# One conditioned transformer layer: HGRN, paged block-sparse attention, gated feed-forward

A Trainium2 kernel in raw Bass, and a series of changes to it. Each change is traced through the code, then its result is given.

The kernel runs one layer for a 256-token prompt and eight 4-token samples, with norm gains and shifts computed from a conditioning vector. SP streams weight tiles into a four-slot ring. ACT copies each tile to a rounded high part in `w_hi`, a subtraction leaves the low part in `w_lo`, and PE multiplies with both parts; each buffer has two parities. Counting semaphores order every step: `w_landed` for the loads, `hi_split` and `lo_split` for two halves per tile, and `w_used` for PE's release of a parity. In the opening section DVE squares the input into `sq`, Pool folds it, PE sums it into PSUM bank 7, ACT takes the root into `rs`, and DVE inverts it and forms `h32` in `normed`, while the first four modulation groups pass from PE through ACT's `arow` and PE's `turn_ada` to DVE's `mod_add`.

## The inputs

The reference program's inputs, by name, type and shape:

~~~text
x_prompt: float32 [1, 256, 1024]
x_sample: float32 [8, 4, 1024]
c_prompt: float32 [1, 1024]
c_sample: float32 [8, 1024]
state_hgrn: float32 [1, 8, 4, 128, 128]
cache_k: float32 [1, 160, 128, 8, 64]
cache_v: float32 [1, 160, 128, 8, 64]
page_table: int32 [8, 16]
hg_lb: float32 [2, 512]
w_ada: float32 [1, 1024, 6144]
b_ada: float32 [1, 6144]
g_pre1: float32 [1, 1024]
g_post1: float32 [1, 1024]
w_in: float32 [1, 1024, 5632]
g_onorm: float32 [1, 128]
w_proj_a: float32 [1, 512, 1024]
w_proj_b: float32 [1, 512, 1024]
w_out: float32 [1, 1024, 1024]
g_pre2: float32 [1, 1024]
g_post2: float32 [1, 1024]
w_gu: float32 [1, 1024, 5632]
w_down: float32 [1, 2816, 1024]
~~~

## The kernel

This version passes the check below. Parts that the changes do not touch are left out, as marked.

~~~python
from contextlib import ExitStack
import numpy as np
import concourse.bass as bass
from concourse import mybir
F32 = mybir.dt.float32
F32R = mybir.dt.float32r
I32 = mybir.dt.int32
U8 = mybir.dt.uint8
ALU = mybir.AluOpType
ACT = mybir.ActivationFunctionType
AX = mybir.AxisListType.X
P = 128
D = 1024
DT = D // P
TP = 256
NSEQ, TS = 8, 4
TSA = NSEQ * TS
T = TP + TSA
CC = 1 + NSEQ
HH, DK = 4, 128
AH, DH = 8, 64
PAIRS = AH // 2
PAST, PAGE = 2048, 128
NPG = PAST // PAGE
MB = 256
NB = PAST // MB
TOPK = 3
DFF = 2816
EPS = 1e-6
NEG = -1.0e30
INW = 5632
PT_ = INW // P
HQ, HF, HI, HG, AQ, AK, AV, UA, UB = 0, 4, 8, 12, 16, 20, 24, 28, 36
NSLOT = 4
BK = 4
BC = 512
SW = (NPG + 1) * 32
WQ = 17 * P
LEVELS = [64, 32, 16, 8, 4, 2, 1]
R_ADA, R_PRE1, R_POST1, R_PRE2, R_POST2, R_LB, R_ON, R_ALL = 0, 48, 56, 64, 72, 80, 88, 89
def constants():
    p = np.arange(P)
    c = {}
    c["ident"] = np.eye(P)
    c["foldc"] = np.zeros((P, CC))
    for i in range(2 * CC):
        c["foldc"][i, i % CC] = 1
    c["ones"] = np.ones((P, P))
    c["eps"] = np.full((P, 1), EPS)
    c["fold"] = (p[:, None] % 32 == p[None, :] % 32).astype(float)
    swap = np.zeros((P, P))
    swap[p ^ 32, p] = 1
# ... lines 53 to 56 left out
    pos = np.concatenate([np.arange(TP), np.tile(PAST + np.arange(TS), NSEQ)]).astype(np.float32)
# ... lines 58 to 64 left out
    c["carry"] = np.tile(start, (P, 1))
# ... lines 66 to 73 left out
    c["tie"] = np.tile(tie.reshape(1, -1), (P, 1))
# ... lines 75 to 83 left out
def level_masks():
    s, t = np.arange(P)[:, None], np.arange(P)[None, :]
    lv = [(s // (2 * m) == t // (2 * m)) & (s % (2 * m) < m) & (t % (2 * m) >= m) for m in LEVELS]
    return np.stack(lv + [s == t], 1).astype(np.int32)
def build(nc, inp, out):
    _, at = constants()
    NCONST = max(e for _, e in at.values())
    FIRST = at["eps"][1]
    base = (nc.sbuf_base + 31) // 32 * 32
    place = {}
    def sb(name, shape, dt=F32, over=None, off=0):
        nonlocal base
        size = int(np.prod(shape[1:])) * (1 if dt == U8 else 4)
# ... lines 97 to 105 left out
    def C(name, rows=P):
        a, e = at[name]
        return const[0:rows, a:e]
# ... lines 109 to 131 left out
    TB = T * 4
    w_hi = sb("w_hi", [P, 2, BK, BC], F32R, "split_area")
    w_lo = sb("w_lo", [P, 2, BK, BC], F32R, "split_area", 2 * BK * BC * 4)
    KT = sb("KT", [P, 2, 4, 512], F32, "split_area")
# ... lines 136 to 150 left out
    S = sb("S", [P, NSEQ, SW], F32, "s_area")
# ... lines 152 to 180 left out
    ps = nc.alloc_psum_tensor("ps", [P, 8, 512], F32)
    made = {}
    def sem(name):
        if name not in made:
            made[name] = nc.alloc_semaphore(name)
        return made[name]
    def over(ap, axis, n):
        a = ap.unsqueeze(axis)
        shape = list(a.shape)
        shape[axis] = n
        return a.broadcast_to(shape)
    ident, ones, fold = C("ident"), C("ones"), C("fold")
    pools = {k: inp[k] for k in ("cache_k", "cache_v")}
    NA = 46
    SAMP = slice(TP, T)
    YB = (0, 2, 5)
    A_ORDER = [("ada", g) for g in range(4)] + [("in", 0)]
    for i in range(7):
        A_ORDER += [("ada", 4 + i), ("in", 1 + i)]
    A_ORDER += [("ada", 11), ("in", 8), ("in", 9), ("in", 10)]
    KV_SLOT = [(NA + j) % NSLOT for j in range(4)]
    B0 = NA + 64
    def w_src(name, row, col, rows=BK * P, width=BC):
        return inp[name][0, bass.ds(row, rows), bass.ds(col, width)].rearrange("(k p) n -> p k n", p=P)
    def slot4(s):
        return ring[:, s, :].rearrange("p (k n) -> p k n", n=BC)
    def load_pages(queue, pool, b, j, which, landed):
        for q in which:
            pg = queue.value_load(pgt[0:1, bass.ds(b * NPG + (4 * j + q), 1)], min_val=0, max_val=pools[pool].shape[1] - 1)
            queue.dma_start(ring[:, KV_SLOT[j], q * 512:(q + 1) * 512], pools[pool][0, bass.ds(pg, 1), :, :].rearrange("o p n -> p (o n)"))\
                .then_inc(sem(f"{landed}{j}"), 16)
    block = nc.Block()
    with block:
        @block.sync
        def _(sp):
            sp.dma_start(crow[0:1, :], inp["c_prompt"]).then_inc(sem("c_landed"), 16)
            sp.dma_start(crow[1:CC, :], inp["c_sample"]).then_inc(sem("c_landed"), 16)
            n = 0
            for kind, g in A_ORDER[:5]:
                for k in range(2):
                    if n == 2:
                        sp.dma_start(xtok[:, 0:2, :], inp["x_prompt"][0].rearrange("(t p) d -> p t d", p=P)).then_inc(sem("x_landed"), 16)
                        sp.dma_start(xtok[0:TSA, 2, :], inp["x_sample"].rearrange("b t d -> (b t) d")).then_inc(sem("x_landed"), 16)
                    if n >= NSLOT:
                        sp.wait_ge(sem("lo_split"), 2 * (n - NSLOT + 1))
                    sp.dma_start(slot4(n % NSLOT), w_src("w_" + kind, k * BK * P, g * BC)).then_inc(sem(f"w_landed{n % NSLOT}"), 16)
                    n += 1
            with sp.Fori(0, 7) as i:
                for j, (kind, g0, k) in enumerate([("ada", 4, 0), ("ada", 4, 1), ("in", 1, 0), ("in", 1, 1)]):
                    s = (n + j) % NSLOT
                    sp.wait_ge(sem("lo_split"), i * 8 + 2 * (n + j - NSLOT + 1))
                    sp.dma_start(slot4(s), w_src("w_" + kind, k * BK * P, (i + g0) * BC)).then_inc(sem(f"w_landed{s}"), 16)
            n += 28
            for kind, g in A_ORDER[19:]:
                for k in range(2):
                    sp.wait_ge(sem("lo_split"), 2 * (n - NSLOT + 1))
                    sp.dma_start(slot4(n % NSLOT), w_src("w_" + kind, k * BK * P, g * BC)).then_inc(sem(f"w_landed{n % NSLOT}"), 16)
                    n += 1
            assert n == NA
            sp.wait_ge(sem("table_landed"), 16)
            for j in range(4):
                sp.wait_ge(sem("lo_split"), 2 * (NA - NSLOT + j + 1))
                load_pages(sp, "cache_k", 0, j, range(3), "k_landed")
            with sp.Fori(1, NSEQ) as b:
# ... lines 245 to 251 left out
            for g in range(4):
                sp.dma_start(S0[:, 2 * g:2 * g + 2], inp["state_hgrn"][0, 2 * g:2 * g + 2].rearrange("b h d e -> d b h e")).then_inc(sem("s0_landed"), 16)
            with sp.Fori(1, NSEQ) as b:
                for j in range(4):
# ... lines 256 to 258 left out
            for cg in range(2):
                for name in ("w_proj_a", "w_proj_b"):
                    sp.wait_ge(sem("value_slots"), n - NSLOT - (NA + 32) + 1)
                    sp.dma_start(slot4(n % NSLOT), w_src(name, 0, cg * BC)).then_inc(sem(f"w_landed{n % NSLOT}"), 16)
                    n += 1
            for cg in range(2):
                for k in range(2):
                    sp.wait_ge(sem("lo_split"), 2 * (n - NSLOT - 64 + 1))
                    sp.dma_start(slot4(n % NSLOT), w_src("w_out", k * BK * P, cg * BC)).then_inc(sem(f"w_landed{n % NSLOT}"), 16)
                    n += 1
            def load_gu(n_of, s, g, k):
                sp.wait_ge(sem("lo_split"), n_of * 2)
                for half in range(2):
                    sp.dma_start(slot4(s)[:, :, half * 256:(half + 1) * 256], w_src("w_gu", k * BK * P, half * DFF + g * 256, width=256))\
                        .then_inc(sem(f"gu_landed{s}"), 16)
# ... lines 274 to 280 left out
            for cg in range(2):
                for c in range(6):
                    rows = min(BK, DFF // P - BK * c)
                    sp.wait_ge(sem("lo_split"), 2 * (n - NSLOT - 64 + 1))
                    sp.dma_start(slot4(n % NSLOT)[:, 0:rows, :], w_src("w_down", c * BK * P, cg * BC, rows=rows * P))\
                        .then_inc(sem(f"w_landed{n % NSLOT}"), 16)
# ... lines 287 to 297 left out
        def _(pool):
            pool.dma_start(prow[R_ADA:R_ADA + 48, :], inp["b_ada"].rearrange("o (r n) -> (o r) n", n=P)).then_inc(sem("par_landed"), 16)
            for r, name in ((R_PRE1, "g_pre1"), (R_POST1, "g_post1"), (R_PRE2, "g_pre2"), (R_POST2, "g_post2")):
                pool.dma_start(prow[r:r + 8, :], inp[name].rearrange("o (r n) -> (o r) n", n=P)).then_inc(sem("par_landed"), 16)
            pool.dma_start(prow[R_LB:R_LB + 8, :], inp["hg_lb"].rearrange("o (r n) -> (o r) n", n=P)).then_inc(sem("par_landed"), 16)
            pool.dma_start(prow[R_ON:R_ON + 1, :], inp["g_onorm"]).then_inc(sem("par_landed"), 16)
            pool.dma_start(pgt[:, :], inp["page_table"].rearrange("(o a) b -> o (a b)", o=1)).then_inc(sem("table_landed"), 16)
            pool.dma_start(const[:, FIRST:], inp["const"][:, FIRST:]).then_inc(sem("const1_landed"), 16)
            pool.dma_start(lvl_i[:, :, :], inp["lvl"]).then_inc(sem("lvl_landed"), 16)
            def h_lower(time):
                for k in range(DT):
                    pool.wait_ge(sem("h_hi"), time * DT + k + 1)
                    pool.tensor_tensor(h_lo[:, k, :], h32[:, k, :], h_hi[:, k, :].bitcast(F32), ALU.subtract).then_inc(sem("h_lo"), 1)
            pool.wait_ge(sem("x_sq"), 1)
            for i, n in enumerate((4, 2, 1)):
                if i:
                    pool.wait_ge(sem("x_folded"), i)
                pool.tensor_tensor(sq[:, 0:n, :], sq[:, 0:n, :], sq[:, n:2 * n, :], ALU.add).then_inc(sem("x_folded"), 1)
            pool.wait_ge(sem("lo_split"), 16)
            for half in range(2):
                pool.wait_ge(sem("hi_split"), 16 + half + 1)
                k = slice(half * 2, half * 2 + 2)
                pool.tensor_tensor(w_lo[:, 0, k, :], slot4(0)[:, k, :], w_hi[:, 0, k, :].bitcast(F32), ALU.subtract).then_inc(sem("lo_split"), 1)
            h_lower(0)
            pool.wait_ge(sem("lvl_landed"), 16)
            pool.tensor_copy(lvl[:, :, :], lvl_i[:, :, :]).then_inc(sem("lvl_ready"), 1)
            pool.wait_ge(sem("lvl_ready"), 1)
            pool.wait_ge(sem("mod_rows_turned"), 12)
            pool.memset(Wq[:, :, :], 0.0).then_inc(sem("wq_zero"), 1)
            pool.wait_ge(sem("wq_zero"), 1)
            pool.wait_ge(sem("v_tok"), 1)
            pool.dma_start(out["v_prompt"][0, 0].rearrange("(t p) h d -> p t (h d)", p=P), vtok[:, 0:2, :]).then_inc(sem("v_stored"), 16)
            pool.dma_start(out["v_sample"][0].rearrange("b t h d -> (b t) (h d)"), vtok[0:TSA, 2, :]).then_inc(sem("v_stored"), 16)
            def queries(b, levels=0):
                if b >= 2:
                    pool.wait_ge(sem("kt_used"), 4 * (b - 1))
                for a in range(4):
                    rows = slice(32 * a, 32 * a + 32)
                    step = 2 * P + TS
                    dst = Wq[rows, b % 2, a * 32:a * 32 + AH * step].rearrange("p (h x) -> p h x", x=step)[:, :, 0:2 * P]
# ... lines 338 to 345 left out
            def diff(li):
# ... lines 347 to 353 left out
                pool.tensor_tensor(xv[:, :, :, m:2 * m], bv[:, :, :, m:2 * m], mid, ALU.subtract)
                pool.tensor_tensor(xv[:, :, :, 0:m], mid, bv[:, :, :, 0:m], ALU.subtract).then_inc(sem("lv_diff"), 1)
            def scale_level(li):
                m, x = LEVELS[li], hx[li % 2]
# ... lines 358 to 385 left out
                    load_pages(pool, "cache_v", b, j, [3], "v3_landed")
            pool.wait_ge(sem("v_stored"), 32)
            pool.wait_ge(sem("k_stored"), 32)
            h_lower(1)
        @block.scalar
        def _(act):
            step = [0]
            def link(ins):
                step[0] += 1
                ins.then_inc(sem("act_step"), 1)
                act.wait_ge(sem("act_step"), step[0])
            act.dma_start(const[:, 0:FIRST], inp["const"][:, 0:FIRST]).then_inc(sem("const0_landed"), 16)
            act.wait_ge(sem("rows_turned"), 1)
            link(act.activation(cs[:, :, :], ps[:, 7, 0:DT * CC].rearrange("p (k c) -> p k c", c=CC), ACT.Silu))
            act.activation(cst[:, :, 0:CC], cs[:, :, :], ACT.Copy).then_inc(sem("c_hi"), 1)
            def hi(w, landed, s, count, par, rows=BK):
                act.wait_ge(sem(f"{landed}{s}"), count)
                for half in range(2):
                    if not isinstance(w, int) or w >= 2:
                        act.wait_ge(sem("w_used"), w * 2 + (half - 3))
                    k = slice(half * rows // 2, (half + 1) * rows // 2)
                    act.activation(w_hi[:, par, k, :], slot4(s)[:, k, :], ACT.Copy).then_inc(sem("hi_split"), 1)
            def hi_a(n):
                hi(n, "w_landed", n % NSLOT, 16 * (n // NSLOT + 1), n % 2)
            def evac_ada(g, w):
                act.wait_ge(sem("w_used"), w * 2 + 2)
                if not isinstance(g, int) or g >= 1:
                    act.wait_ge(sem("mod_rows_turned"), g)
                act.activation(arow[:, :], ps[0:2 * CC, 4, :], ACT.Copy).then_inc(sem("ada_rows"), 1)
            def evac_in(g, w):
                for j in range(4):
                    if j < 3:
                        act.wait_ge(sem("tile_done"), g * 3 + (j + 1))
                    else:
                        act.wait_ge(sem("w_used"), w * 2 + 2)
                    act.activation(proj[:, bass.ds(g * 4 + j, 1), :], ps[:, j:j + 1, 0:T], ACT.Copy).then_inc(sem("tile_out"), 1)
            def h_upper(time):
                for k in range(DT):
                    act.wait_ge(sem("h_ready"), time * DT + k + 1)
                    act.activation(h_hi[:, k, :], h32[:, k, :], ACT.Copy).then_inc(sem("h_hi"), 1)
            hi_a(0)
            hi_a(1)
            for k in range(0, DT, 2):
                act.wait_ge(sem("x_turned"), k + 2)
                act.activation(xT[:, k:k + 2, :], ps[:, k % 4:k % 4 + 2, 0:T], ACT.Copy).then_inc(sem("x_ready"), 1)
            act.wait_ge(sem("rows_turned"), 2)
            act.activation(cols[:, :], ps[:, 6, 0:R_ALL], ACT.Copy).then_inc(sem("cols_ready"), 1)
            for g in range(1, 4):
                hi_a(2 * g)
                evac_ada(g - 1, 2 * g - 1)
                hi_a(2 * g + 1)
                if g == 2:
                    act.wait_ge(sem("x_sum"), 1)
                    act.wait_ge(sem("const0_landed"), 16)
                    act.activation(rs[:, :], ps[:, 7, 0:T], ACT.Sqrt, scale=1.0 / D, bias=C("eps")).then_inc(sem("root"), 1)
            hi_a(8)
            evac_ada(3, 7)
            h_upper(0)
            hi_a(9)
            with act.Fori(0, 7) as i:
                hi(i * 4 + 10, "w_landed", 2, i * 16 + 48, 0)
                evac_in(i, i * 4 + 9)
                hi(i * 4 + 11, "w_landed", 3, i * 16 + 48, 1)
                hi(i * 4 + 12, "w_landed", 0, i * 16 + 64, 0)
                evac_ada(i + 4, i * 4 + 11)
                hi(i * 4 + 13, "w_landed", 1, i * 16 + 64, 1)
            act.wait_ge(sem("lb_arg"), 1)
            act.activation(lbt[:, 1:3, :], lbt[:, 1:3, :], ACT.Exp).then_inc(sem("lb_exp"), 1)
            hi_a(38)
# ... lines 455 to 462 left out
            def keys(b, *blocks):
                for j in blocks:
                    if b == 0:
                        act.wait_ge(sem("lo_split"), 2 * (NA - NSLOT + j + 1))
                    else:
                        act.wait_ge(sem("key_slots"), 4 * b + j - 3)
                    load_pages(act, "cache_k", b, j, [3], "k_landed")
# ... lines 470 to 498 left out
            def scores(b):
                act.wait_ge(sem("kt_used"), 4 * (b + 1))
                act.activation(S[:, b, 0:512], ps[:, b % 2, :], ACT.Copy).then_inc(sem("scores_out"), 1)
            def level_exp(li):
                r = TP if LEVELS[li] > 2 else T
                act.wait_ge(sem("lv_diff"), li + 1)
                act.activation(hx[li % 2][:, :, 0:r], hx[li % 2][:, :, 0:r], ACT.Exp).then_inc(sem("lv_exp"), 1)
# ... lines 506 to 529 left out
            def value_pages(b, *blocks):
                for j in blocks:
                    if b == 0:
                        act.wait_ge(sem("key_slots"), 4 * NSEQ - 3 + j)
                    else:
                        act.wait_ge(sem("value_slots"), 4 * b + j - 3)
                    load_pages(act, "cache_v", b, j, [2], "v_landed")
# ... lines 537 to 542 left out
            for b in range(NSEQ):
                act.wait_ge(sem("s_chosen"), b + 1)
                act.activation(S[:, b, :], S[:, b, :], ACT.Exp, bias=stat[:, 304 + b:305 + b], accum_out=stat[:, 320 + b:321 + b]).then_inc(sem("s_exp"), 1)
            value_pages(1, 0, 1, 2, 3)
            value_pages(2, 0, 1, 2)
# ... lines 548 to 555 left out
            for t in range(2):
                act.activation(hx[1][:, :, t * P:(t + 1) * P], ps[:, 4 + t, :].rearrange("p (h d) -> p h d", h=HH), ACT.Sqrt, scale=1.0 / DK, bias=C("eps"))
            act.activation(hx[1][:, :, SAMP], ps[:, 6, 0:HH * TSA].rearrange("p (h d) -> p h d", h=HH), ACT.Sqrt, scale=1.0 / DK, bias=C("eps")).then_inc(sem("o_root"), 1)
            value_pages(3, 1, 2)
            act.wait_ge(sem("state_p"), 1)
            act.dma_start(out["state_p"][0, 0].rearrange("h d e -> d h e"), Sfin[:, :, :]).then_inc(sem("st_stored"), 16)
            def pa_pair(a):
                act.wait_ge(sem("pv_done"), 2 * a + 2)
                act.activation(proj[:, AQ + a, 0:TP], ps[:, 7, 0:TP], ACT.Copy).then_inc(sem("ob_p"), 1)
# ... lines 565 to 586 left out
            def hi_b(w, rows=BK):
                n = w + 64
                s = n % NSLOT
                before = (NA + NSLOT - 1 - s) // NSLOT + (2 if w >= 76 else 0)
                hi(w, "w_landed", s, 16 * (before + (n - (B0 if w < 76 else 76 + 64)) // NSLOT + 1), w % 2, rows)
            act.wait_ge(sem("oa_ready"), HH)
            hi_b(46)
            act.wait_ge(sem("st_stored"), 16)
            act.wait_ge(sem("ob_p"), PAIRS)
            act.wait_ge(sem("ob_s"), 2)
            act.activation(ob_hi[:, :, :], proj[:, AQ:AQ + 4, :], ACT.Copy).then_inc(sem("oab_hi"), 1)
            def m_split(cg):
                act.wait_ge(sem("merged"), cg + 1)
                act.activation(m_hi[:, 4 * cg:4 * cg + 4, :], proj[:, UA + 4 * cg:UA + 4 * cg + 4, :], ACT.Copy).then_inc(sem("m_hi"), 1)
            def y_evac(cg):
                for j in range(4 * cg, 4 * cg + 4):
                    if j % 4 < 3:
                        act.wait_ge(sem("y1_done"), 3 * cg + j % 4 + 1)
                    else:
                        act.wait_ge(sem("w_used"), 104 + 4 * cg)
                    act.activation(proj[:, j, :], ps[:, j % 4, 0:T], ACT.Copy).then_inc(sem("y1_out"), 1)
# ... lines 608 to 623 left out
            act.wait_ge(sem("y1_sum"), 1)
            act.activation(rs[:, :], ps[:, 4, 0:T], ACT.Sqrt, scale=1.0 / D, bias=C("eps")).then_inc(sem("root"), 1)
            for k in range(DT):
                act.wait_ge(sem("x1_ready"), k + 1)
                act.activation(sq[:, k, :], xT[:, k, :], ACT.Square).then_inc(sem("x1_sq"), 1)
            act.wait_ge(sem("x1_sum"), 1)
            act.activation(rs[:, :], ps[:, 5, 0:T], ACT.Sqrt, scale=1.0 / D, bias=C("eps")).then_inc(sem("root"), 1)
            h_upper(1)
            def gates(g, base):
                act.wait_ge(sem("gu_done"), g * 3 + 2)
                act.wait_ge(sem("fu_ready"), g + 1)
                act.activation(fa[:, :, :], ps[:, base:base + 2, 0:T], ACT.Silu).then_inc(sem("silu_done"), 1)
            def f_split(g):
                act.wait_ge(sem("fu_ready"), g + 2)
                act.activation(f_hi[:, bass.ds(g * 2, 2), :], fu[:, :, :], ACT.Copy).then_inc(sem("f_hi"), 1)
# ... lines 639 to 648 left out
            def hi_d(i):
                hi_b(76 + i, 2 if i % 6 == 5 else BK)
            def y2_evac(cg):
                for j in range(4):
                    if j < 3:
                        act.wait_ge(sem("y2_done"), 3 * cg + j + 1)
                    else:
                        act.wait_ge(sem("w_used"), 164 + 12 * cg)
                    act.activation(y2[:, 4 * cg + j, :], ps[:, 4 * (1 - cg) + j, 0:T], ACT.Copy).then_inc(sem("y2_out"), 1)
# ... lines 658 to 667 left out
            act.wait_ge(sem("y2_sum"), 1)
            act.activation(rs[:, :], ps[:, 4, 0:T], ACT.Sqrt, scale=1.0 / D, bias=C("eps")).then_inc(sem("root"), 1)
            for half in range(2):
                act.wait_ge(sem("y_turned"), half + 1)
# ... lines 672 to 674 left out
        def _(dve):
            step = [0]
            def link(ins):
                step[0] += 1
                ins.then_inc(sem("dve_step"), 1)
                dve.wait_ge(sem("dve_step"), step[0])
            def lo(w, s, par, rows=BK):
                for half in range(2):
                    dve.wait_ge(sem("hi_split"), w * 2 + (half + 1))
                    k = slice(half * rows // 2, (half + 1) * rows // 2)
                    dve.tensor_tensor(w_lo[:, par, k, :], slot4(s)[:, k, :], w_hi[:, par, k, :].bitcast(F32), ALU.subtract).then_inc(sem("lo_split"), 1)
            def lo_a(n):
                lo(n, n % NSLOT, n % 2)
            def mod_add(g):
                dve.wait_ge(sem("mod_rows_turned"), g + 1)
                dve.tensor_tensor(modT[:, bass.ds(g * 4, 4), :], ps[:, 5, 0:4 * CC].rearrange("p (k c) -> p k c", c=CC),
                                  over(cols[:, bass.ds(g * 4 + R_ADA, 4)], 2, CC), ALU.add).then_inc(sem("mod_ready"), 1)
            def mark(ins):
                step[0] += 1
                ins.then_inc(sem("dve_step"), 1)
                return step[0]
            def need(n):
                dve.wait_ge(sem("dve_step"), n)
            def normed(dst, src, tmp, g, s, root, done):
                sv = lambda x: x[:, :, SAMP].rearrange("p k (b t) -> p k b t", t=TS)
                link(dve.tensor_tensor(sv(tmp), sv(src), over(g[:, :, 1:CC], 3, TS), ALU.mult))
                if root is None:
                    dve.wait_ge(sem("rs_ready"), 1)
                else:
                    dve.wait_ge(sem("root"), root)
                    link(dve.reciprocal(rs[:, :], rs[:, :]))
                link(dve.tensor_tensor(tmp[:, :, SAMP], tmp[:, :, SAMP], over(rs[:, SAMP], 1, DT), ALU.mult))
                at = mark(dve.tensor_tensor(sv(dst), sv(tmp), sv(dst) if s is None else over(s[:, :, 1:CC], 3, TS), ALU.add))
                t = [mark(dve.tensor_tensor(tmp[:, 0, 0:TP], src[:, 0, 0:TP], rs[:, 0:TP], ALU.mult))]
                for k in range(DT):
                    if k + 1 < DT:
                        t.append(mark(dve.tensor_tensor(tmp[:, k + 1, 0:TP], src[:, k + 1, 0:TP], rs[:, 0:TP], ALU.mult)))
                    need(t[k])
                    if s is None:
                        ins = dve.scalar_tensor_tensor(dst[:, k, 0:TP], tmp[:, k, 0:TP], g[:, k, 0:1], dst[:, k, 0:TP], ALU.mult, ALU.add)
                    else:
                        ins = dve.tensor_scalar(dst[:, k, 0:TP], tmp[:, k, 0:TP], g[:, k, 0:1], s[:, k, 0:1], ALU.mult, ALU.add)
                    ins.then_inc(sem(done), 1)
            def part(k):
                return modT[:, 8 * k:8 * k + 8, :]
            dve.wait_ge(sem("c_hi"), 1)
            dve.tensor_tensor(cst[:, :, CC:2 * CC], cs[:, :, :], cst[:, :, 0:CC].bitcast(F32), ALU.subtract).then_inc(sem("c_lo"), 1)
            lo_a(0)
            lo_a(1)
            dve.wait_ge(sem("x_ready"), DT // 2)
            dve.tensor_tensor(sq[:, :, :], xT[:, :, :], xT[:, :, :], ALU.mult).then_inc(sem("x_sq"), 1)
            for g in range(1, 4):
                lo_a(2 * g)
                lo_a(2 * g + 1)
                if g == 1:
                    dve.wait_ge(sem("cols_ready"), 1)
                mod_add(g - 1)
                if g == 2:
                    dve.wait_ge(sem("root"), 1)
                    dve.reciprocal(rs[:, :], rs[:, :]).then_inc(sem("rs_ready"), 1)
            mod_add(3)
            dve.wait_ge(sem("mod_ready"), 4)
            link(dve.scalar_tensor_tensor(gain[:, :, :], part(1), 1.0, over(cols[:, R_PRE1:R_PRE1 + DT], 2, CC), ALU.add, ALU.mult))
            normed(h32, xT, h32, gain, part(0), None, "h_ready")
            dve.wait_ge(sem("lo_split"), 18)
            lo_a(9)
            with dve.Fori(0, 7) as i:
                lo(i * 4 + 10, 2, 0)
                lo(i * 4 + 11, 3, 1)
                lo(i * 4 + 12, 0, 0)
                lo(i * 4 + 13, 1, 1)
                mod_add(i + 4)
            lb0, lb1 = cols[:, R_LB:R_LB + 4], cols[:, R_LB + 4:R_LB + 8]
            link(dve.tensor_tensor(lbt[:, 0, :], lb0, lb1, ALU.max))
            dve.tensor_tensor(lbt[:, 1, :], lb0, lbt[:, 0, :], ALU.subtract)
            dve.tensor_tensor(lbt[:, 2, :], lb1, lbt[:, 0, :], ALU.subtract).then_inc(sem("lb_arg"), 1)
            for n in range(38, 42):
                lo_a(n)
            mod_add(11)
            lo_a(42)
            cosb, sinb = over(C("cos"), 1, 4), over(C("sin"), 1, 4)
            dve.wait_ge(sem("const1_landed"), 16)
            for j, (t0, scale) in enumerate(((AQ, DH ** -0.5), (AK, 1.0))):
# ... lines 758 to 761 left out
                link(dve.scalar_tensor_tensor(x, x, scale, cosb, ALU.mult, ALU.mult))
                dve.tensor_tensor(x, x, sq[:, 4 * j:4 * j + 4, :], ALU.add).then_inc(sem("roped"), 1)
                lo_a(43 + j)
            link(dve.memset(Qbd[:, :, :, :], 0.0))
# ... lines 766 to 779 left out
            dve.wait_ge(sem("w_used"), 2 * NA)
            dve.tensor_copy(Qrep[:, :, :, :].rearrange("p a s t -> p s a t"), ps[:, 7, :].rearrange("p (s a t) -> p s a t", s=4, a=PAIRS)).then_inc(sem("q_spread"), 1)
            dve.wait_ge(sem("own_scored"), 1)
            link(dve.memset(S[:, :, 512:SW], NEG))
            dve.tensor_tensor(S[0:32, :, 512:SW], ps[0:32, 2, 0:256].rearrange("p (b k) -> p b k", b=NSEQ),
                              C("own", 32).rearrange("p (b k) -> p b k", b=NSEQ), ALU.add).then_inc(sem("own_out"), 1)
            def turn_keys(u):
                dve.wait_ge(sem(f"k_landed{u % 4}"), (u // 4 + 1) * 64)
                if u >= 2:
                    dve.wait_ge(sem("kt_used"), u - 1)
                dve.transpose(KT[:, u % 2, :, :], ring[:, KV_SLOT[u % 4], :].rearrange("p (g n) -> p g n", n=512)).then_inc(sem("key_slots"), 1)
            def st(k, n=NSEQ * NB):
                return stat[:, k:k + n]
            gpart, gate, pen, bmax = st(0), st(64), st(128), st(192)
            rmax, lane4, omax, shift = st(256, 8), st(264, 32), st(296, 8), st(304, 8)
            rden, rrow = st(312, 8), st(364, 2)
            bn = "p (b n) -> p b n"
            cached = S[:, :, 0:512].rearrange("p b (n k) -> p b n k", n=NB)
            def block_sums(b):
                dve.wait_ge(sem("scores_out"), b + 1)
                dve.tensor_reduce(gpart[:, b * NB:(b + 1) * NB], cached[:, b], AX, ALU.add).then_inc(sem("gate_parts"), 1)
                dve.tensor_reduce(bmax[:, b * NB:(b + 1) * NB], cached[:, b], AX, ALU.max)
            def keep(gi):
                dve.wait_ge(sem("gram_done"), gi + 1)
                if gi:
                    dve.wait_ge(sem("kept"), gi)
                li = gi - 1
                mask = lvl[:, 7 if gi == 0 else li, :]
# ... lines 808 to 834 left out
            dve.tensor_tensor(kp, bp[:, :, :, P - 1:P].broadcast_to([P, HH, 2, P]), bp, ALU.subtract)
            dve.tensor_tensor(ks, bs[:, :, :, TS - 1:TS].broadcast_to([P, HH, NSEQ, TS]), bs, ALU.subtract).then_inc(sem("kd_ready"), 1)
            turn_keys(4)
            dve.memset(hA[:, :, :, :], 0.0)
# ... lines 839 to 879 left out
            def choose(b):
                dve.tensor_tensor(cached[:, b], cached[:, b], over(pen[:, b * NB:(b + 1) * NB], 2, 64), ALU.add).then_inc(sem("s_chosen"), 1)
            choose(0)
            choose(1)
            dve.wait_ge(sem("max_spread"), 1)
            dve.tensor_scalar(shift, ps[:, 1, 64:72], -1.0, None, ALU.mult).then_inc(sem("shift_ready"), 1)
            dve.wait_ge(sem("d_done"), 1)
            for b in range(NSEQ):
# ... lines 888 to 892 left out
            def sample_values(h):
                dve.tensor_tensor(vms[:, :, :], over(hvs[:, h, :], 1, NSEQ), over(C("seq", TSA), 2, DK), ALU.mult).then_inc(sem("vm_ready"), 1)
# ... lines 895 to 918 left out
            def o_normed(h):
                if h == 0:
                    dve.wait_ge(sem("o_root"), 1)
                    dve.wait_ge(sem("silu_g"), 1)
                link(dve.reciprocal(hx[1][:, h, :], hx[1][:, h, :]))
                link(dve.tensor_tensor(hb[:, h, :], hb[:, h, :], hx[1][:, h, :], ALU.mult))
                dve.scalar_tensor_tensor(proj[:, HQ + h, :], hb[:, h, :], cols[:, R_ON:R_ON + 1], proj[:, HG + h, :], ALU.mult, ALU.mult).then_inc(sem("oa_ready"), 1)
            def sample_out(g):
                dve.wait_ge(sem("v_summed"), g + 1)
                dve.scalar_tensor_tensor(om[:, :, :], ps[:, g, :].rearrange("p (h d) -> p h d", h=AH), rrow[:, g:g + 1],
                                         over(C("ownhead"), 2, DH), ALU.mult, ALU.mult).then_inc(sem("om_ready"), 1)
                dve.wait_ge(sem("ob_turned"), g + 1)
                dve.tensor_copy(proj[:, AQ:AQ + 4, TP + 16 * g:TP + 16 * g + 16], ps[:, (2, 7)[g], 0:64].rearrange("p (a t) -> p a t", a=PAIRS)).then_inc(sem("ob_s"), 1)
            def pa_mask(h):
                bank = 4 + h % 2
# ... lines 934 to 941 left out
            def pa_norm(h):
                dve.wait_ge(sem("pa_exp"), h + 1)
                link(dve.reciprocal(den[:, h % 2, :], den[:, h % 2, :]))
                dve.tensor_scalar(pa[:, h % 2, 0:P], pa[:, h % 2, 0:P], den[:, h % 2, 0:1], None, ALU.mult)
                dve.tensor_scalar(pa[:, h % 2, P:3 * P], pa[:, h % 2, P:3 * P], den[:, h % 2, 1:2], None, ALU.mult).then_inc(sem("pa_ready"), 1)
            for h in range(AH):
                if h in (1, 3):
# ... lines 949 to 953 left out
                if h == 5:
                    dve.wait_ge(sem("oab_hi"), 1)
                    dve.tensor_tensor(oa_lo[:, :, :], proj[:, HQ:HQ + 4, :], oa_hi[:, :, :].bitcast(F32), ALU.subtract).then_inc(sem("oab_lo"), 1)
            sample_out(0)
            def lo_b(w, rows=BK):
                lo(w, (w + 64) % NSLOT, w % 2, rows)
            def gated(cg, j):
                u = proj[:, (UA, UB)[j] + 4 * cg:(UA, UB)[j] + 4 * cg + 4, :]
                dve.wait_ge(sem("w_used"), 2 * (46 + 2 * cg + j + 1))
                dve.tensor_tensor(u, ps[:, 4 * j:4 * j + 4, 0:T], u, ALU.mult).then_inc(sem("gated"), 1)
            def merge(cg):
                ua, ub = proj[:, UA + 4 * cg:UA + 4 * cg + 4, :], proj[:, UB + 4 * cg:UB + 4 * cg + 4, :]
                dve.wait_ge(sem("gated"), 2 * cg + 2)
                dve.tensor_tensor(ua, ua, ub, ALU.add).then_inc(sem("merged"), 1)
            def m_lower(cg):
                dve.wait_ge(sem("m_hi"), cg + 1)
                dve.tensor_tensor(m_lo[:, 4 * cg:4 * cg + 4, :], proj[:, UA + 4 * cg:UA + 4 * cg + 4, :],
                                  m_hi[:, 4 * cg:4 * cg + 4, :].bitcast(F32), ALU.subtract).then_inc(sem("m_lo"), 1)
            def y1_squares(cg):
                for a, e in ((0, 4),) if cg == 0 else ((4, 5), (5, 6), (6, 7), (7, 8)):
                    dve.wait_ge(sem("y1_out"), e)
                    dve.tensor_tensor(proj[:, 8 + a:8 + e, :], proj[:, a:e, :], proj[:, a:e, :], ALU.mult).then_inc(sem("y1_sq"), 1)
            sample_out(1)
            lo_b(46)
            dve.wait_ge(sem("oab_hi"), 2)
            dve.tensor_tensor(ob_lo[:, :, :], proj[:, AQ:AQ + 4, :], ob_hi[:, :, :].bitcast(F32), ALU.subtract).then_inc(sem("oab_lo"), 1)
            lo_b(47)
            dve.wait_ge(sem("sig_u"), 1)
# ... lines 982 to 1004 left out
            def product(g, base):
                dve.wait_ge(sem("silu_done"), g + 1)
                dve.wait_ge(sem("w_used"), g * 4 + 112)
                dve.wait_ge(sem("f_lo"), g + 1)
                dve.tensor_tensor(fu[:, :, :], ps[:, base + 2:base + 4, 0:T], fa[:, :, :], ALU.mult).then_inc(sem("fu_ready"), 1)
            def f_lower(g):
                dve.wait_ge(sem("f_hi"), g + 1)
                dve.tensor_tensor(f_lo[:, bass.ds(g * 2, 2), :], fu[:, :, :], f_hi[:, bass.ds(g * 2, 2), :].bitcast(F32), ALU.subtract).then_inc(sem("f_lo"), 1)
            dve.nop().then_inc(sem("fu_ready"), 1)
            dve.nop().then_inc(sem("f_lo"), 1)
# ... lines 1015 to 1023 left out
            def y2_squares(cg):
                for a, e in ((0, 4),) if cg == 0 else ((4, 5), (5, 6), (6, 7), (7, 8)):
                    dve.wait_ge(sem("y2_out"), e)
                    dve.tensor_tensor(sq[:, a:e, :], y2[:, a:e, :], y2[:, a:e, :], ALU.mult).then_inc(sem("y2_sq"), 1)
            def lo_d(i):
                lo_b(76 + i, 2 if i % 6 == 5 else BK)
# ... lines 1030 to 1046 left out
        def _(pe):
            def three(dst, lhs, x_hi, x_lo, first, last):
                h, l = lhs
                pe.matmul(dst, h, x_hi, start=first, stop=False)
                pe.matmul(dst, h, x_lo, start=False, stop=False)
                return pe.matmul(dst, l, x_hi, start=False, stop=last)
            def ada(w, par, k, g=None):
                if k == 0 and g is not None:
                    pe.wait_ge(sem("ada_rows"), g)
                for kt in range(BK):
                    if kt % 2 == 0:
                        pe.wait_ge(sem("lo_split"), w * 2 + (kt // 2 + 1))
                    c = k * BK + kt
                    pe.matmul(ps[0:2 * CC, 4, :], cst[:, c, :], w_hi[:, par, kt, :], start=c == 0, stop=False)
# ... lines 1061 to 1063 left out
            def turn_ada(g):
                pe.wait_ge(sem("ada_rows"), g + 1)
                if not isinstance(g, int) or g >= 1:
                    pe.wait_ge(sem("mod_ready"), g)
                for j in range(4):
                    ins = pe.matmul(ps[:, 5, j * CC:(j + 1) * CC], arow[:, j * P:(j + 1) * P], C("foldc", 2 * CC), start=True, stop=True)
                ins.then_inc(sem("mod_rows_turned"), 1)
            def dense(w, par, x_hi, x_lo, kts, first, last, done, bank0=0, free=None, rows=BK):
                for half in range(2):
                    pe.wait_ge(sem("lo_split"), w * 2 + (half + 1))
                    for j in range(4):
                        if free is not None and half == 0:
# ... lines 1076 to 1081 left out
                        elif last and done and half == 1:
                            ins.then_inc(sem(done), 1)
            pe.wait_ge(sem("const0_landed"), 16)
            pe.wait_ge(sem("c_landed"), 32)
            for k in range(DT):
# ... lines 1087 to 1090 left out
            ada(1, 1, 1)
            pe.wait_ge(sem("x_landed"), 32)
            for k in range(DT):
                if k >= 4 and k % 2 == 0:
# ... lines 1095 to 1101 left out
            for g in range(1, 4):
# ... lines 1103 to 1105 left out
                if g == 1:
                    pe.wait_ge(sem("x_folded"), 3)
                    pe.matmul(ps[:, 7, 0:T], ones, sq[:, 0, :], start=True, stop=True).then_inc(sem("x_sum"), 1)
            turn_ada(3)
            pe.wait_ge(sem("h_lo"), 4)
# ... lines 1111 to 1124 left out
            def swap(j, t0):
                if j:
                    pe.wait_ge(sem("swap_used"), 1)
                for k in range(4):
                    ins = pe.matmul(ps[:, 4 + k, 0:T], C("swap"), proj[:, t0 + k, :], start=True, stop=True)
                ins.then_inc(sem("swapped"), 1)
            def to_tokens(t0, done):
                for tt in range(3):
                    rows = P if tt < 2 else TSA
                    for a in range(PAIRS):
                        ins = pe.transpose(ps[0:rows, 4 + tt, a * P:(a + 1) * P], proj[:, t0 + a, tt * P:tt * P + rows], ident)
                ins.then_inc(sem(done), 1)
# ... lines 1137 to 1211 left out
            def hgrn_states():
                pe.wait_ge(sem("kept"), 8)
                for tt, bank in ((0, 2), (1, 7)):
                    for h in range(HH):
                        ins = pe.matmul(ps[:, bank, h * DK:(h + 1) * DK], hktok[:, tt, h, :], hvtok[:, tt, h, :], start=True, stop=True)
                ins.then_inc(sem("d_done"), 1)
# ... lines 1218 to 1234 left out
            def sample_states(h):
                pe.wait_ge(sem("vm_ready"), h + 1)
                if h >= 1:
                    pe.wait_ge(sem("state_s"), h)
                for g in range(2):
                    ins = pe.matmul(ps[:, 2 + g, :], hks[:, h, :], vms[:, 4 * g:4 * g + 4, :], start=True, stop=True)
                ins.then_inc(sem("ds_done"), 1)
            def o_sum():
                pe.wait_ge(sem("o_sq"), 1)
                for tt in range(3):
                    n = P if tt < 2 else TSA
                    ins = pe.matmul(ps[:, 4 + tt, 0:HH * n], ones, hx[0][:, :, tt * P:tt * P + n], start=True, stop=True)
                ins.then_inc(sem("o_sum"), 1)
            def sample_out(g):
                pe.wait_ge(sem("om_ready"), g + 1)
                if g:
                    pe.wait_ge(sem("ob_p"), PAIRS)
                else:
                    pe.wait_ge(sem("state_s"), HH)
# ... lines 1254 to 1266 left out
            def pa_turn(h):
                pe.wait_ge(sem("pa_ready"), h + 1)
                if h >= 1:
                    pe.wait_ge(sem("paT_ready"), h)
                for c in range(3):
                    ins = pe.transpose(ps[:, 6, c * P:(c + 1) * P], pa[:, h % 2, c * P:(c + 1) * P], ident)
                ins.then_inc(sem("pa_turned"), 1)
# ... lines 1274 to 1300 left out
            def probs_sum():
                pe.wait_ge(sem("s_exp"), NSEQ)
                pe.matmul(ps[:, 1, 128:136], fold, stat[:, 320:328], start=True, stop=True).then_inc(sem("probs_sum"), 1)
# ... lines 1304 to 1333 left out
            pe.wait_ge(sem("m_lo"), 1)
            def sum_squares(src, which, first, last, bank, done, each=None):
                for i, k in enumerate(which):
                    if each:
# ... lines 1338 to 1355 left out
            dense(55, 1, h_hi, h_lo, 4, False, True, "gu_done")
            pe.wait_ge(sem("root"), 3)
            with pe.Fori(0, 5) as i:
                pe.wait_ge(sem("fu_ready"), i * 2 + 1)
# ... lines 1360 to 1386 left out
INPUTS = ["x_prompt", "x_sample", "c_prompt", "c_sample", "state_hgrn", "cache_k", "cache_v", "page_table", "hg_lb",
          "w_ada", "b_ada", "g_pre1", "g_post1", "w_in", "g_onorm", "w_proj_a", "w_proj_b", "w_out", "g_pre2", "g_post2",
          "w_gu", "w_down"]
OUTPUTS = {
# ... lines 1391 to 1395 left out
def kernel(**inputs):
# ... lines 1397 to 1404 left out
    inp = {k: nc.dram_tensor(k, a.shape, mybir.dt.from_np(a.dtype), kind="ExternalInput").ap() for k, a in arrays.items()}
    out = {k: nc.dram_tensor("out_" + k, s, F32, kind="ExternalOutput").ap() for k, s in OUTPUTS.items()}
# ... lines 1407 to 1410 left out
~~~

## The check

Each version is built for the chip and then run in the instruction-level simulator with its race detector on. The run must end, and the outputs must be finite and agree with the reference within bounds. A version can fail by a data race (a PSUM bank conflict among them), a semaphore race, a deadlock, NaN or inf, wrong values, a read of memory that it has not written, or a refusal by the build. The simulator fills memory that was never written with NaN and refuses most reads of bytes that still belong to an earlier tile.

## Change 1, to the kernel above

~~~diff
--- before.py
+++ after.py
@@ -191,6 +191,7 @@
         return a.broadcast_to(shape)
     ident, ones, fold = C("ident"), C("ones"), C("fold")
     pools = {k: inp[k] for k in ("cache_k", "cache_v")}
+    AQK = PAIRS
     NA = 46
     SAMP = slice(TP, T)
     YB = (0, 2, 5)
@@ -726,8 +727,6 @@
             for g in range(1, 4):
                 lo_a(2 * g)
                 lo_a(2 * g + 1)
-                if g == 1:
-                    dve.wait_ge(sem("cols_ready"), 1)
                 mod_add(g - 1)
                 if g == 2:
                     dve.wait_ge(sem("root"), 1)
@@ -792,7 +791,7 @@
                 return stat[:, k:k + n]
             gpart, gate, pen, bmax = st(0), st(64), st(128), st(192)
             rmax, lane4, omax, shift = st(256, 8), st(264, 32), st(296, 8), st(304, 8)
-            rden, rrow = st(312, 8), st(364, 2)
+            rden, total, rrow = st(312, 8), st(320, 8), st(364, 2)
             bn = "p (b n) -> p b n"
             cached = S[:, :, 0:512].rearrange("p b (n k) -> p b n k", n=NB)
             def block_sums(b):
~~~

The change removes DVE's wait on `cols_ready` before the first `mod_add`, and adds the names `AQK` and `total`, which no printed line uses. Two things are to be checked: whether ACT's write of `cols` is ordered before `mod_add(0)` reads it through the chain ending in `mod_rows_turned`, and whether the new names leave every existing view of `stat`, including columns 320 to 327, as it was.

ACT issues `act.activation(cols[:, :], ps[:, 6, 0:R_ALL], ACT.Copy)` before its `g` loop. The first pass then runs `hi_a(2)`, two copies, and `evac_ada(0, 1)`, whose `arow` copy raises `ada_rows` to 1. The Trainium skill's page "PSUM — Partial Sum Buffer" states that ScalarE's queue is strict FIFO and that an increment attached to an engine instruction fires on its completion.

PE's `turn_ada(0)` waits for `ada_rows` at 1 before its matmuls raise `mod_rows_turned` to 1. `mod_add(0)` waits for that count and only then reads columns 0 to 3 of `cols`. The write of `cols` is therefore ordered ahead of the read.

`total` is `st(320, 8)`, a slice `stat[:, 320:328]` that emits no instruction. Three names meet three values, so `rden` keeps columns 312 to 319 and `rrow` 364 and 365. ACT's `accum_out=stat[:, 320 + b:321 + b]` and PE's `stat[:, 320:328]` are written out separately, and `AQK` is the integer 4. Every view of `stat` is as it was.

Verdict: it passes the check.

Result: the version passed the check.

## Change 2, on top of change 1

~~~diff
--- before.py
+++ after.py
@@ -34,7 +34,9 @@
 NSLOT = 4
 BK = 4
 BC = 512
-SW = (NPG + 1) * 32
+KEYS = PAST + 32
+SW = KEYS // 4 + 24
+SW = 17 * 32
 WQ = 17 * P
 LEVELS = [64, 32, 16, 8, 4, 2, 1]
 R_ADA, R_PRE1, R_POST1, R_PRE2, R_POST2, R_LB, R_ON, R_ALL = 0, 48, 56, 64, 72, 80, 88, 89
@@ -219,9 +221,6 @@
             n = 0
             for kind, g in A_ORDER[:5]:
                 for k in range(2):
-                    if n == 2:
-                        sp.dma_start(xtok[:, 0:2, :], inp["x_prompt"][0].rearrange("(t p) d -> p t d", p=P)).then_inc(sem("x_landed"), 16)
-                        sp.dma_start(xtok[0:TSA, 2, :], inp["x_sample"].rearrange("b t d -> (b t) d")).then_inc(sem("x_landed"), 16)
                     if n >= NSLOT:
                         sp.wait_ge(sem("lo_split"), 2 * (n - NSLOT + 1))
                     sp.dma_start(slot4(n % NSLOT), w_src("w_" + kind, k * BK * P, g * BC)).then_inc(sem(f"w_landed{n % NSLOT}"), 16)
@@ -314,11 +313,6 @@
                 if i:
                     pool.wait_ge(sem("x_folded"), i)
                 pool.tensor_tensor(sq[:, 0:n, :], sq[:, 0:n, :], sq[:, n:2 * n, :], ALU.add).then_inc(sem("x_folded"), 1)
-            pool.wait_ge(sem("lo_split"), 16)
-            for half in range(2):
-                pool.wait_ge(sem("hi_split"), 16 + half + 1)
-                k = slice(half * 2, half * 2 + 2)
-                pool.tensor_tensor(w_lo[:, 0, k, :], slot4(0)[:, k, :], w_hi[:, 0, k, :].bitcast(F32), ALU.subtract).then_inc(sem("lo_split"), 1)
             h_lower(0)
             pool.wait_ge(sem("lvl_landed"), 16)
             pool.tensor_copy(lvl[:, :, :], lvl_i[:, :, :]).then_inc(sem("lvl_ready"), 1)
@@ -396,6 +390,8 @@
                 ins.then_inc(sem("act_step"), 1)
                 act.wait_ge(sem("act_step"), step[0])
             act.dma_start(const[:, 0:FIRST], inp["const"][:, 0:FIRST]).then_inc(sem("const0_landed"), 16)
+            act.dma_start(xtok[:, 0:2, :], inp["x_prompt"][0].rearrange("(t p) d -> p t d", p=P)).then_inc(sem("x_landed"), 16)
+            act.dma_start(xtok[0:TSA, 2, :], inp["x_sample"].rearrange("b t d -> (b t) d")).then_inc(sem("x_landed"), 16)
             act.wait_ge(sem("rows_turned"), 1)
             link(act.activation(cs[:, :, :], ps[:, 7, 0:DT * CC].rearrange("p (k c) -> p k c", c=CC), ACT.Silu))
             act.activation(cst[:, :, 0:CC], cs[:, :, :], ACT.Copy).then_inc(sem("c_hi"), 1)
@@ -435,12 +431,11 @@
                 hi_a(2 * g)
                 evac_ada(g - 1, 2 * g - 1)
                 hi_a(2 * g + 1)
-                if g == 2:
-                    act.wait_ge(sem("x_sum"), 1)
-                    act.wait_ge(sem("const0_landed"), 16)
-                    act.activation(rs[:, :], ps[:, 7, 0:T], ACT.Sqrt, scale=1.0 / D, bias=C("eps")).then_inc(sem("root"), 1)
+            act.wait_ge(sem("x_sum"), 1)
+            act.wait_ge(sem("const0_landed"), 16)
+            act.activation(rs[:, :], ps[:, 7, 0:T], ACT.Sqrt, scale=1.0 / D, bias=C("eps")).then_inc(sem("root"), 1)
+            evac_ada(3, 7)
             hi_a(8)
-            evac_ada(3, 7)
             h_upper(0)
             hi_a(9)
             with act.Fori(0, 7) as i:
@@ -699,11 +694,8 @@
             def normed(dst, src, tmp, g, s, root, done):
                 sv = lambda x: x[:, :, SAMP].rearrange("p k (b t) -> p k b t", t=TS)
                 link(dve.tensor_tensor(sv(tmp), sv(src), over(g[:, :, 1:CC], 3, TS), ALU.mult))
-                if root is None:
-                    dve.wait_ge(sem("rs_ready"), 1)
-                else:
-                    dve.wait_ge(sem("root"), root)
-                    link(dve.reciprocal(rs[:, :], rs[:, :]))
+                dve.wait_ge(sem("root"), root)
+                link(dve.reciprocal(rs[:, :], rs[:, :]))
                 link(dve.tensor_tensor(tmp[:, :, SAMP], tmp[:, :, SAMP], over(rs[:, SAMP], 1, DT), ALU.mult))
                 at = mark(dve.tensor_tensor(sv(dst), sv(tmp), sv(dst) if s is None else over(s[:, :, 1:CC], 3, TS), ALU.add))
                 t = [mark(dve.tensor_tensor(tmp[:, 0, 0:TP], src[:, 0, 0:TP], rs[:, 0:TP], ALU.mult))]
@@ -728,14 +720,11 @@
                 lo_a(2 * g)
                 lo_a(2 * g + 1)
                 mod_add(g - 1)
-                if g == 2:
-                    dve.wait_ge(sem("root"), 1)
-                    dve.reciprocal(rs[:, :], rs[:, :]).then_inc(sem("rs_ready"), 1)
             mod_add(3)
             dve.wait_ge(sem("mod_ready"), 4)
             link(dve.scalar_tensor_tensor(gain[:, :, :], part(1), 1.0, over(cols[:, R_PRE1:R_PRE1 + DT], 2, CC), ALU.add, ALU.mult))
-            normed(h32, xT, h32, gain, part(0), None, "h_ready")
-            dve.wait_ge(sem("lo_split"), 18)
+            normed(h32, xT, h32, gain, part(0), 1, "h_ready")
+            lo_a(8)
             lo_a(9)
             with dve.Fori(0, 7) as i:
                 lo(i * 4 + 10, 2, 0)
~~~

The change moves the `xtok` loads to ACT's queue, tile 8's low split from Pool to DVE, the `rs` reciprocal into `normed`, and ACT's root after its loop, and respells `SW`. Two things are to be checked: whether `lo_split` still counts tiles in order without a cyclic wait around `lo_a(8)`, and whether `rs` is inverted once, after `root`, before `normed` multiplies by it.

DVE now runs `lo_a(0)` to `lo_a(9)` in order, two increments each, so `lo_a(8)` gives `lo_split` 17 and 18. It waits for `hi_split` 17 and 18 from ACT's `hi_a(8)`, which stands before `h_upper(0)` and needs no `h_ready`. Ahead of it, `evac_ada(3, 7)` needs `w_used` 16, whose tiles wait for `lo_split` up to 16, and SP loads tile 8 at `lo_split` 10. None of these needs 17 or 18, so no circle forms.

ACT writes `rs` after `x_sum` and raises `root` to 1. `normed` waits for `root` at 1 and runs `link(dve.reciprocal(rs[:, :], rs[:, :]))`, which waits on `dve_step` before any multiply by `rs`. The reciprocal at `g == 2` is deleted, so the root is inverted exactly once.

The `xtok` loads stood behind no wait on SP, since 2 is below `NSLOT`, and PE still waits for both with `x_landed` at 32. `SW` is 2080 // 4 + 24 = 544, and 17 * 32 is also 544.

Verdict: it passes the check.

Result: the version passed the check.

## Change 3, to the kernel above

~~~diff
--- before.py
+++ after.py
@@ -434,12 +434,11 @@
                 hi_a(2 * g)
                 evac_ada(g - 1, 2 * g - 1)
                 hi_a(2 * g + 1)
-                if g == 2:
-                    act.wait_ge(sem("x_sum"), 1)
-                    act.wait_ge(sem("const0_landed"), 16)
-                    act.activation(rs[:, :], ps[:, 7, 0:T], ACT.Sqrt, scale=1.0 / D, bias=C("eps")).then_inc(sem("root"), 1)
+            act.wait_ge(sem("x_sum"), 1)
+            act.wait_ge(sem("const0_landed"), 16)
+            act.activation(rs[:, :], ps[:, 7, 0:T], ACT.Sqrt, scale=1.0 / D, bias=C("eps")).then_inc(sem("root"), 1)
+            evac_ada(3, 7)
             hi_a(8)
-            evac_ada(3, 7)
             h_upper(0)
             hi_a(9)
             with act.Fori(0, 7) as i:
~~~

The change moves ACT's square root into `rs` from the second pass of the `g` loop to after the loop, and puts `evac_ada(3, 7)` ahead of `hi_a(8)`. Two things are to be checked: whether ACT can reach the `root` increment while DVE waits for it at `g == 2`, and whether `w_used` can reach the count `evac_ada(3, 7)` needs before tile 8 is split.

Before its `root` wait at `g == 2`, DVE has run `lo_a(4)`, `lo_a(5)` and `mod_add(1)`: `lo_split` goes to 12 and `mod_rows_turned` has been seen at 2. ACT's third pass asks for `w_used` 9 and 10 in `hi_a(6)`, `w_used` 12 and `mod_rows_turned` 2 in `evac_ada(2, 5)`, and `w_used` 11 and 12 in `hi_a(7)`. Those are tiles 4 and 5, which need `lo_split` 9 to 12. SP loads tiles 6 and 7 at `lo_split` 6 and 8. `x_sum` needs Pool's three folds, which follow `x_sq`, raised before DVE's loop. ACT thus reaches `root` on counts already granted.

`evac_ada(3, 7)` asks for `w_used` 16 and `mod_rows_turned` 3. With `root` raised, DVE runs `lo_a(6)` and `lo_a(7)` on `hi_split` 13 to 16 from that third pass, so `lo_split` reaches 16. `ada_rows` 3 came from `evac_ada(2, 5)` and `mod_ready` 2 from `mod_add(1)`, so `turn_ada(2)` runs. Tile 8 owns counts 17 and 18, which none of these waits asks for.

Verdict: it passes the check.

Result: the version passed the check.

## Change 4, on top of change 2

~~~diff
--- before.py
+++ after.py
@@ -431,11 +431,12 @@
                 hi_a(2 * g)
                 evac_ada(g - 1, 2 * g - 1)
                 hi_a(2 * g + 1)
-            act.wait_ge(sem("x_sum"), 1)
-            act.wait_ge(sem("const0_landed"), 16)
-            act.activation(rs[:, :], ps[:, 7, 0:T], ACT.Sqrt, scale=1.0 / D, bias=C("eps")).then_inc(sem("root"), 1)
+                if g == 2:
+                    act.wait_ge(sem("x_sum"), 1)
+                    act.wait_ge(sem("const0_landed"), 16)
+                    act.activation(rs[:, :], ps[:, 7, 0:T], ACT.Sqrt, scale=1.0 / D, bias=C("eps")).then_inc(sem("root"), 1)
+            hi_a(8)
             evac_ada(3, 7)
-            hi_a(8)
             h_upper(0)
             hi_a(9)
             with act.Fori(0, 7) as i:
~~~

The change puts ACT's square root into `rs` back in the second pass of the `g` loop, and puts `hi_a(8)` ahead of `evac_ada(3, 7)`. Two things are to be checked: whether `x_sum` can arrive while ACT waits for it at `g == 2`, and whether `hi_a(8)` overwrites `w_hi` parity 0 only after PE has finished with tile 6.

ACT's `x_sum` wait now follows `hi_a(4)`, `evac_ada(1, 3)` and `hi_a(5)`. The matmul that raises `x_sum` is in PE's `g == 1` pass and waits for `x_folded` at 3. Pool gives those three counts after `x_sq`, which DVE raises before its loop once `x_ready` is 4, and ACT gave `x_ready` before its own loop. `evac_ada(1, 3)` has already waited for `w_used` 8, so tiles 2 and 3 are behind PE. DVE waits for `root` only inside `normed`, after `mod_add(3)`. Nothing that `x_sum` needs stands behind ACT's wait.

`hi_a(8)` waits for `w_used` 8 * 2 + (0 - 3) = 13 before half 0 and 14 before half 1. Since `evac_ada` counts a finished tile as `w * 2 + 2`, these are the two halves of tile 6, the last user of parity 0. That tile needs `lo_split` 13 and 14, fed by `hi_a(6)`, and `ada_rows` 3 from `evac_ada(2, 5)`; both stand earlier on ACT. Each half is overwritten after its readers, and `evac_ada(3, 7)` then needs `w_used` 16, to which tile 8 contributes nothing.

Verdict: it passes the check.

Result: the version passed the check.

## Change 5, on top of change 2

~~~diff
--- before.py
+++ after.py
@@ -723,7 +723,7 @@
             mod_add(3)
             dve.wait_ge(sem("mod_ready"), 4)
             link(dve.scalar_tensor_tensor(gain[:, :, :], part(1), 1.0, over(cols[:, R_PRE1:R_PRE1 + DT], 2, CC), ALU.add, ALU.mult))
-            normed(h32, xT, h32, gain, part(0), 1, "h_ready")
+            normed(h32, xT, sq, gain, part(0), 1, "h_ready")
             lo_a(8)
             lo_a(9)
             with dve.Fori(0, 7) as i:
~~~

The change makes the first `normed` call use `sq`, instead of `h32` itself, as its temporary buffer. Two things are to be checked: whether Pool's folds and PE's `x_sum` matmul have finished with `sq` before `normed` first writes it, ahead of its wait on `root`, and whether every slice of `h32` is complete, sample columns included, when `h_ready` counts it.

The first instruction of `normed` writes the sample columns of `sq`, before the `root` wait. DVE has by then passed `mod_add(3)`, which waits for `mod_rows_turned` at 4, raised by PE's `turn_ada(3)`. That call stands after the `x_sum` matmul that reads `sq[:, 0, :]`, and the Trainium skill's page "TensorE: Matmul & The Clock Gate" states that matmuls complete in program order. The matmul itself waited for `x_folded` at 3, and Pool waits for 1 and 2 between its folds, so all three folds are done. Pool and PE are finished with `sq` at that first write.

For `h32`, the instruction marked `at` writes all sample columns from `sq` plus the shift, and the next mark is `t[0]`. `need(t[0])` waits for a `dve_step` total that includes the increment of `at`, so the sample columns are complete before the first `h_ready`. For each `k`, `need(t[k])` covers `sq[:, k, 0:TP]`, and the `tensor_scalar` that fills `h32[:, k, 0:TP]` carries the `h_ready` increment. ACT's `h_upper(0)` at count k + 1 reads a whole slice.

Verdict: it passes the check.

Result: the version passed the check.

## Change 6, on top of change 1

~~~diff
--- before.py
+++ after.py
@@ -34,7 +34,9 @@
 NSLOT = 4
 BK = 4
 BC = 512
-SW = (NPG + 1) * 32
+KEYS = PAST + 32
+SW = KEYS // 4 + 24
+SW = 17 * 32
 WQ = 17 * P
 LEVELS = [64, 32, 16, 8, 4, 2, 1]
 R_ADA, R_PRE1, R_POST1, R_PRE2, R_POST2, R_LB, R_ON, R_ALL = 0, 48, 56, 64, 72, 80, 88, 89
@@ -314,7 +316,6 @@
                 if i:
                     pool.wait_ge(sem("x_folded"), i)
                 pool.tensor_tensor(sq[:, 0:n, :], sq[:, 0:n, :], sq[:, n:2 * n, :], ALU.add).then_inc(sem("x_folded"), 1)
-            pool.wait_ge(sem("lo_split"), 16)
             for half in range(2):
                 pool.wait_ge(sem("hi_split"), 16 + half + 1)
                 k = slice(half * 2, half * 2 + 2)
~~~

The change removes Pool's wait for `lo_split` to reach 16 before its split of tile 8, and writes `SW` as `17 * 32` after two intermediate definitions. Two things are to be checked: whether `lo_split` counts 15 and 16 can come only from DVE's `lo_a(7)`, before Pool's increments, and whether PE has finished reading tile 6 from `w_lo` parity 0 when Pool overwrites it.

DVE's `lo_a(0)` to `lo_a(7)` give `lo_split` 1 to 16, and Pool's two halves of tile 8 add two more. After the folds, the one wait left in front of Pool's first half is `hi_split` at 17. ACT raises that in `hi_a(8)` after `w_used` 8 * 2 + (0 - 3) = 13, the first half of tile 6, which PE reads after `lo_split` 13. The order reaches DVE's count 13 and stops. Counts 14, 15 and 16 have no order against Pool's increment.

SP's loop with `i` = 0, `j` = 0 and `n` = 10 waits for `lo_split` at 2 * (10 - 4 + 1) = 14, then loads slot 2, where tile 6 lies. Thirteen counts from DVE and one from Pool make 14, so the load can start while `lo_a(6)` still reads its second half of that slot. The same total can come from either engine, which is a race on `lo_split`.

The `w_lo` overwrite is covered: Pool's halves follow `hi_split` 17 and 18, raised after `w_used` 13 and 14. `SW` is 544 in every spelling.

Verdict: it fails with a semaphore race.

Result: the version failed with a semaphore race.

~~~text
SemaphoreRace: Pool (I-1090) increments semaphore 106:lo_split from 16 to 17 and is not ordered after SP (I-7444)'s wait for it >= 14, which can be met by DVE (I-3149) (incremented it to 14) and also by this update: on hardware the wait may pass after either.
~~~
